# A change to a kernel

A Trainium2 kernel in raw Bass. Each change is traced through the code before it is run; then its result is given, and at the end why.

## The inputs

From the reference program:

~~~python
D_MODEL = 1024
BATCH = 1
SEQ = 512
DEPTH = 1
HEAD_DIM = 64
ATTN_PAIRS = ((128, 1), (512, 4), (2048, 16))
ATTN_GROUPS = 3
ATTN_HEADS_PER_GROUP = 8
ATTN_BLOCK = 64
ROPE_THETA = 10000.0
RET_HEADS = 8
RET_QK_DIM = 64
RET_V_DIM = 128
RET_CHUNK = 128
MOE_GROUPS = 8
MOE_EXPERTS_PER_GROUP = 8
MOE_N_EXPERTS = MOE_GROUPS * MOE_EXPERTS_PER_GROUP
MOE_TOP_K = 2
MOE_HIDDEN = 512
MOE_BLOCK = 128
NORM_EPS = 1e-6
ATTN_W = ATTN_GROUPS * ATTN_HEADS_PER_GROUP * HEAD_DIM
ATTN_OUT_W = ATTN_HEADS_PER_GROUP * HEAD_DIM
RET_QK_W = RET_HEADS * RET_QK_DIM
RET_V_W = RET_HEADS * RET_V_DIM
IN_SPLIT_POINTS = (ATTN_W, 2 * ATTN_W, 3 * ATTN_W,
                   3 * ATTN_W + RET_QK_W, 3 * ATTN_W + 2 * RET_QK_W,
                   3 * ATTN_W + 2 * RET_QK_W + RET_V_W,
                   3 * ATTN_W + 2 * RET_QK_W + 2 * RET_V_W)
IN_W = IN_SPLIT_POINTS[-1] + 2 * D_MODEL
DEPTH_2 = 2
D_MIX = D_MODEL
MLA_HEADS = 4
MLA_NOPE = 128
MLA_ROPE = 64
MLA_V = 128
def setup_inputs(seed=0):
    out = dict(first_inputs(seed))
    for name, value in second_inputs(seed + 1).items():
        if name != "x":
            out[name + "_2"] = value
    return out
def setup_inputs(seed=0):
    import zlib
    import numpy as np
    out = dict(_drawn_inputs(seed))
    spreads = {}
    factors = {'b_branch_gate': 5.31,
     'ret_gn_w': 2.783,
     'moe_b_group': 6.992,
     'moe_b_expert': 3.96,
     'norm_final_w': 2.682,
     'g_qn_2': 8.0,
     'g_kvn_2': 8.0,
     's_pool_2': 8.0,
     'b_mconv_2': 8.0,
     'b_i_2': 64.0,
     'g_mh_2': 8.0,
     'b_fconv_2': 8.0}
    for name, (base, spread) in spreads.items():
        noise = np.random.default_rng([zlib.crc32(name.encode()), seed]).standard_normal(out[name].shape)
        drawn = base * np.exp(spread * noise) if base else spread * noise
        out[name] = __import__('jax').numpy.asarray(drawn.astype(out[name].dtype))
    for name, factor in factors.items():
        out[name] = (out[name] * factor).astype(out[name].dtype)
    return out
~~~

## The kernel

This version passes the check below. Parts that the changes do not touch are left out, as marked.

~~~python
import numpy as np
import concourse.bass as bass
from concourse import mybir
from contextlib import ExitStack
f32 = mybir.dt.float32
i32 = mybir.dt.int32
ALU = mybir.AluOpType
ACT = mybir.ActivationFunctionType
AX = mybir.AxisListType
P = 128
S = 512
T = S // P
D = 1024
KT = D // P
EPS = 1e-6
NEG = -1.0e30
AG, AH, HD = 3, 8, 64
# ... lines 18 to 20 left out
RH, RK, RV = 8, 64, 128
WB = 2 * S - P
WOFF = S - P
CW = 384
class Tick:
# ... lines 26 to 31 left out
    def wait(self, n):
        self.eng.wait_ge(self.sem, n)
# ... lines 34 to 68 left out
    at, out = 0, {}
# ... lines 70 to 89 left out
RET_UNITS = [u for u in UORDER if u[0] == "ret"]
# ... lines 91 to 127 left out
class Space:
    def __init__(self, arena, at=0):
        self.arena, self.at = arena, at
    def __call__(self, *shape):
        n = int(np.prod(shape))
        v = self.arena[:, self.at:self.at + n]
        self.at += n
        assert self.at <= ARENA, self.at
        if len(shape) == 2:
            v = v.rearrange("p (a b) -> p a b", a=shape[0])
        if len(shape) == 3:
            v = v.rearrange("p (a b c) -> p a b c", a=shape[0], b=shape[1])
        return v
# ... lines 141 to 144 left out
    m.arena = arena
    sp = Space(arena)
    m.h = sp(T, D)
    m.aT = sp(KT, S)
# ... lines 149 to 155 left out
    sp = Space(arena, m.free)
    at = sp.at
# ... lines 158 to 163 left out
    m.gnw, m.gate_b, m.half = sp(D), sp(16), sp(1)
    m.ring_at = sp.at
    m.ring = [sp(KT, CW) for _ in range(NSLOT)]
    at = sp.at
# ... lines 168 to 188 left out
    at = sp.at
# ... lines 190 to 233 left out
    return sum(n for _, n, _ in MLOADS[c])
def load_chunk(sp, A, m, G, c):
    n = load_width(c)
    at = KT * P * sum(load_width(i) for i in range(c))
    src = A["w_in"][at:at + KT * P * n].rearrange("(p k n) -> p k n", p=P, k=KT)
    sp.dma_start(m.ring[c % NSLOT][:, :, 0:n], src).then_inc(G[f"w_in{c % NSLOT}"], 16)
def steps_of_chunk(c):
    return [s for s in range(NPROJ) if chunk_no(s) == c]
def first_of_mixer(sp, A, m, G):
    consts = A["consts"]
    cols, _ = const_columns()
# ... lines 245 to 250 left out
    sp.dma_start(m.tabs.rearrange("p a b -> p (a b)"),
                 consts[:, cols["fwd"][0]:cols["fwd"][0] + 3 * WB]).then_inc(G["tables_in"], 16)
# ... lines 253 to 257 left out
    need = Need(sp)
# ... lines 259 to 291 left out
def pe_mixer(nc, pe, m, G, banks):
    need = Need(pe)
    for s in range(NSTEP):
        if s < NPROJ:
# ... lines 296 to 300 left out
            for k in range(KT):
# ... lines 302 to 304 left out
                else:
                    rows = m.aT[:, k, t::4] if kind == "A" and b else m.aT[:, k, tile(t)]
# ... lines 307 to 317 left out
        if u and u[0] == "att":
# ... lines 319 to 323 left out
            for i, (h, g, t, bank, col, ks) in enumerate(ATT_PARTS[part]):
                rows = slice(HD * h, HD * h + HD)
# ... lines 326 to 329 left out
        if u and u[0] == "ret":
            _, hp, k, _ = u
            r, rows = RET_UNITS.index(u), slice(RK * k, RK * k + RK)
# ... lines 333 to 373 left out
def act_mixer(nc, act, A, m, G, banks):
    need = Need(act)
    step = Tick(act, G["act_step"])
    for s in range(NSTEP):
# ... lines 378 to 403 left out
        if s - 1 in ROPES:
# ... lines 405 to 407 left out
            src = banks[2][:, 0:2 * P].rearrange("p (i c) -> p i c", i=2)
            if kind == "A":
                need(G["s_done"], 2 * ATT_BANKS * (a - 1))
                dst = m.qk[a % 2][:, b, :, tile(t)]
            else:
                need(G["rs_done"], 8 * (a - 1))
                dst = m.rqk[a % 2][:, :, tile(t)]
            act.activation(dst, src, ACT.Copy).then_inc(G["qk_ready"], 1)
# ... lines 416 to 437 left out
        if u and u[0] == "att":
# ... lines 439 to 441 left out
            for hs, g, ts, bank, col in ATT_OUT[part]:
                n = HD * len(hs) * len(ts)
                src = banks[bank][:, col:col + n].rearrange("p (t h d) -> p t h d", t=len(ts), h=len(hs))
# ... lines 445 to 459 left out
def dve_mixer(nc, dve, m, G, banks):
    need = Need(dve)
# ... lines 462 to 464 left out
    neg, z, r, r2, s, lo = (m.ls[:, i, :] for i in range(6))
    step.wait(step(dve.tensor_scalar(neg, x, -1.0, None, ALU.mult)))
# ... lines 467 to 469 left out
    step.wait(step(dve.tensor_scalar(r2, z, 2.0, None, ALU.add)))
    step.wait(step(dve.reciprocal(r2, r2)))
    step.wait(step(dve.tensor_tensor(r, z, r2, ALU.mult)))
    step.wait(step(dve.tensor_tensor(r2, r, r, ALU.mult)))
    step.wait(step(dve.tensor_scalar(s, r2, 1.0 / 19, 1.0 / 17, ALU.mult, ALU.add)))
    for k in (15, 13, 11, 9, 7, 5, 3, 1):
        step.wait(step(dve.tensor_tensor(s, s, r2, ALU.mult)))
        step.wait(step(dve.tensor_scalar(s, s, 1.0 / k, None, ALU.add)))
    step.wait(step(dve.tensor_tensor(s, s, r, ALU.mult)))
    dve.scalar_tensor_tensor(m.lg.rearrange("p a b -> p (a b)"), s, -2.0, lo, ALU.mult, ALU.add)\
       .then_inc(G["lg_ready"], 1)
    for sn in range(NSTEP):
# ... lines 482 to 497 left out
        if u and u[0] == "att":
# ... lines 499 to 516 left out
            step.wait(step.n)
# ... lines 518 to 524 left out
        if u and u[0] == "ret":
# ... lines 526 to 529 left out
            for kt in range(T):
                need(G["rs_done"], 4 * r + kt + 1)
                c0 = WOFF - kt * P
# ... lines 533 to 536 left out
        if u and u[0] == "ret":
# ... lines 538 to 541 left out
            step.wait(k)
# ... lines 543 to 549 left out
            step.wait(step.n)
# ... lines 551 to 563 left out
def dve_mix_weights(dve, step, need, m, G, q):
# ... lines 565 to 567 left out
    step.wait(step(dve.tensor_tensor(m.top, tops[0], tops[1], ALU.max)))
    step.wait(step(dve.tensor_tensor(m.top, m.top, tops[2], ALU.max)))
    for g in range(AG):
        ins = dve.tensor_tensor(m.dif[:, g, :].rearrange("p (t h) -> p t h", t=T), tops[g], m.top, ALU.subtract)
# ... lines 572 to 574 left out
def dve_mix(dve, step, need, m, G, q):
# ... lines 576 to 582 left out
    step.wait(n)
    step.wait(step(dve.tensor_tensor(m.sden, m.wden[:, 0, :], m.wden[:, 1, :], ALU.add)))
    step.wait(step(dve.tensor_tensor(m.sden, m.sden, m.wden[:, 2, :], ALU.add)))
    step.wait(step(dve.reciprocal(m.sden, m.sden)))
    step.wait(step(dve.tensor_tensor(m.wden, m.dif, m.sden.unsqueeze(1).broadcast_to([P, AG, T * 2]), ALU.mult)))
# ... lines 588 to 592 left out
    step.wait(n)
    step.wait(step(dve.tensor_tensor(parts[0], parts[0], parts[1], ALU.add)))
    dve.tensor_tensor(y, parts[0], parts[2], ALU.add).then_inc(G["y_done"], 1)
def pool_mixer(nc, pool, A, m, G, y_slots):
    need = Need(pool)
# ... lines 598 to 600 left out
    pool.dma_start(y_slots[MAIN * CAP:, :].rearrange("(p a) (h n) -> p (a h) n", p=P, h=2),
                   zero.unsqueeze(1).broadcast_to([P, MORE * CAP // P * 2, 512])).then_inc(G["y_zeroed"], 16)
    step = Tick(pool, G["pool_step"])
    pool.memset(m.half, -0.5).then_inc(G["pool_step"], 1)
    step.n += 1
    for s in range(NSTEP):
# ... lines 607 to 614 left out
        if u and u[0] == "ret":
# ... lines 616 to 618 left out
            step.wait(step(pool.tensor_tensor(m.dt[r % 2], m.e12[:, 0, :], m.e12[:, 1, :], ALU.mult)))
# ... lines 620 to 622 left out
        if u and u[0] == "ret":
            r, (_, hp, k, _) = RET_UNITS.index(u), u
            need(G["var_ready"], r + 1)
            step.wait(step(pool.tensor_scalar(m.rstd, m.bmv[:, :, 1], EPS, None, ALU.add)))
# ... lines 627 to 632 left out
            step.wait(step(pool.tensor_tensor(m.rn2, m.rn, m.rg[hp % 2][:, :, tile(k)], ALU.mult)))
            w = m.gnw[:, tile(r)].unsqueeze(1).broadcast_to([P, T, RV])
            pool.tensor_tensor(m.y_ret[:, :, tile(r)], m.rn2, w, ALU.mult).then_inc(G["ry_ready"], 1)
def mixer_block(nc, m, G, banks, A, y_slots, by_token):
    with nc.Block() as block:
        @block.sync
        def _(sp):
            consts = A["consts"]
            cols, _ = const_columns()
            def table(dst, name, sem):
                a, n = cols[name]
                sp.dma_start(dst, consts[:, a:a + n]).then_inc(G[sem], 16)
# ... lines 645 to 667 left out
    sp = Space(m.arena, at)
# ... lines 669 to 677 left out
    for _ in range(n):
# ... lines 679 to 683 left out
def norm_block(nc, m, G, banks, v, kind, dst, w, b=None, eps=EPS, nln=0, runs=False, further=None, first=None, weight_in=False):
# ... lines 685 to 787 left out
    at = m.rqk_at
# ... lines 789 to 793 left out
def merge_block(nc, m, G, banks, A):
    merge_memory(m)
    with nc.Block() as block:
# ... lines 797 to 816 left out
        def _(pe):
            for i in range(3 * T):
# ... lines 819 to 821 left out
                src = m.y_att[:, t, :] if k == 0 else m.y_ret[:, t, 512 * (k - 1):512 * k]
# ... lines 823 to 875 left out
CAP = 32
# ... lines 877 to 889 left out
    sp = Space(arena, m.free)
# ... lines 891 to 895 left out
    m.before, m.ones = sp(P), sp(P)
# ... lines 897 to 909 left out
    m.G = sp(T, P)
# ... lines 911 to 915 left out
    at = sp.at
# ... lines 917 to 937 left out
def loads_of_router(sp, m, G, A):
    cols, _ = const_columns()
    consts = A["consts"]
    def load(dst, src):
        sp.dma_start(dst, src, allow_slow_non_contiguous=True).then_inc(G["rw_in"], 16)
# ... lines 943 to 946 left out
    for dst, name in ((m.iota, "iota"), (m.before, "before"), (m.ones, "ones"), (m.piota, "piota")):
        load(dst, consts[:, cols[name][0]:cols[name][0] + cols[name][1]])
    for at in range(WSLOT):
# ... lines 950 to 952 left out
def sp_moe(sp, m, G, A, eb_dram):
    def loads(i, n):
        for x in range(n):
            pp, j = x // 6, x % 6
            sp.wait_ge(G["up_done" if j < 4 else "down_done"], 4 * i + pp + 1)
# ... lines 958 to 967 left out
    with sp.If(n > 0):
        sp.wait_ge(G["up_done"], NE // 2)
# ... lines 970 to 976 left out
def pe_moe(pe, m, G, banks):
# ... lines 978 to 991 left out
        ins = pe.matmul(banks[7][:, 0:NE], m.ones, m.both[:, u, :], start=(u == 0), stop=(u == T - 1))
# ... lines 993 to 1001 left out
    def pair(i, pp, last):
# ... lines 1003 to 1014 left out
        ins.then_inc(G["up_done"], 1)
# ... lines 1016 to 1074 left out
def act_moe(act, m, G, banks, y_slots):
# ... lines 1076 to 1089 left out
    def experts(i, last):
        for pp in range(4):
            h, pr = pp // 2, pp % 2
            act.wait_ge(G["up_done"], 4 * i + pp + 1)
# ... lines 1094 to 1097 left out
            act.activation(m.ht, turned[:, :, 0:2 * CAP], ACT.Copy).then_inc(G["ht_ready"], 1)
            act.wait_ge(G["yo_ready"], 4 * i + pp + 3)
            rows = y_slots[bass.ds(8 * CAP * i + 2 * CAP * pp, 2 * CAP), :]
# ... lines 1101 to 1131 left out
def dve_moe(dve, m, G, banks):
    step = Tick(dve, G["r_step"])
    def do(ins):
        step.wait(step(ins))
    def over(x, n):
        return x.unsqueeze(2).broadcast_to([P, T, n])
    def first(x, top, oh, idx, tmp):
        do(dve.tensor_reduce(top, x, AX.X, ALU.max))
        do(dve.tensor_tensor(tmp, x, over(top, 8), ALU.is_equal))
        i8 = m.iota[:, 0:8].unsqueeze(1).broadcast_to([P, T, 8])
# ... lines 1142 to 1148 left out
        ins = dve.tensor_tensor(m.lg[:, t, :], banks[t][:, 0:NG + NE], m.rb, ALU.add)
        step(ins)
    step.wait(T)
# ... lines 1152 to 1154 left out
    step(dve.tensor_tensor(m.r8[0], gl, over(gmax, 8), ALU.subtract))
    step.wait(step.n)
# ... lines 1157 to 1159 left out
    do(dve.tensor_tensor(pr, el, m.r8[2].unsqueeze(3).broadcast_to([P, T, NG, GE]), ALU.mult))
# ... lines 1161 to 1166 left out
    do(dve.tensor_tensor(m.r1[2], m2, m1, ALU.subtract))
    dve.sem_inc(G["r_exp_in"], 1)
    eid = m.k8[0]
    for k, i in enumerate((i1, i2)):
        do(dve.scalar_tensor_tensor(eid[:, k, :], gidx, float(GE), i, ALU.mult, ALU.add))
        i64 = m.iota[:, 0:NE].unsqueeze(1).broadcast_to([P, T, NE])
        do(dve.tensor_tensor(m.pick[k], i64, over(eid[:, k, :], NE), ALU.is_equal))
    step(dve.tensor_tensor(m.both, m.pick[0], m.pick[1], ALU.add))
    step.wait(step.n)
# ... lines 1176 to 1192 left out
    def picks(width, n0):
        io = m.iota[:, 0:width].unsqueeze(1).broadcast_to([P, T, width])
        for k, g in enumerate((m.G1, m.G)):
            dve.tensor_tensor(g[:, :, 0:width], io,
                              m.yrel[:, k, :].unsqueeze(2).broadcast_to([P, T, width]),
# ... lines 1198 to 1209 left out
    do(dve.tensor_tensor(m.e64[3], m.e64[2], m.e64[1], ALU.subtract))
    for k in range(2):
        do(dve.tensor_tensor(prod, m.pick[k], m.e64[3].unsqueeze(1).broadcast_to([P, T, NE]), ALU.mult))
# ... lines 1213 to 1218 left out
    do(dve.scalar_tensor_tensor(ost, ost, float(MAIN - 1), eid, ALU.add, ALU.subtract))
# ... lines 1220 to 1289 left out
QL, KL, RP = 384, 256, 64
# ... lines 1291 to 1293 left out
DFF = 2816
NJ = DFF // P
# ... lines 1296 to 1299 left out
LSLOT = 3
NLN = 1 + 2 * L2
SLOT = KT * 512
NBLK = T * (T + 1) // 2
def layer_memory(arena):
# ... lines 1305 to 1310 stand in the diff
    m.nw, m.nb = sp(D), sp(D)
    m.lncol = sp(NLN, 2 * KT)
    m.nst, m.nmv = sp(T, 12), sp(T, 2)
    m.nss, m.nve, m.nrs, m.nmr, m.nrms = (sp(T) for _ in range(5))
    m.nhalf2 = sp(1)
    m.raw_at = at = sp.at
    m.raw = sp(T, RAW)
    n = Space(arena, at)
    m.ssb, m.pt = n(NBLK * P), n(NBLK * P)
    at = sp.at
    m.so = sp(T, XH * XD)
    m.fw = Space(arena, at)(D)
    m.trig_at = sp.at
    m.cos, m.sin, m.nsin = (sp(T, HD // 2) for _ in range(3))
    m.trig = Space(arena, m.trig_at)(3 * T * HD // 2)
# ... lines 1326 to 1331 left out
    m.wf = sp(NJ, 4)
# ... lines 1333 to 1339 left out
    at = sp.at
    m.yg = [Space(arena, at + D * i)(D) for i in range(2 * T)]
    m.lT = sp(6, S)
    m.sdx = [Space(arena, at + 1280 * i)(1280) for i in range(2)]
    m.kra, m.krb, m.krr = sp(T, 2, 32), sp(T, 2, 32), sp(T, 2 * RP)
    at = sp.at
    m.xp = Space(arena, at)(T, 256)
# ... lines 1347 to 1353 left out
    at = sp.at
    m.xq = sp(2, 3 + S)
    m.cv = sp(2, S)
    m.hm = Space(arena, at)(T * XH, XD)
    m.hmt = Space(arena, at)(T, XH * XD)
# ... lines 1359 to 1363 left out
    at = sp.at
    m.yp = Space(arena, at)(2, S)
    m.wt = sp(NBLK * P)
    m.ssq, m.rs2, m.rs1 = sp(2, T), sp(2, T), sp(2, T)
    m.mixT = m.aT
    f = Space(arena, m.ff_at)
    m.hidT = f(NJ, S)
    m.ff_gp = f.at
# ... lines 1372 to 1381 stand in the diff
    "l_small": 16 * 9, "lw_in0": 16 * 3, "lw_in1": 16 * 4, "lw_in2": 16 * 2, "l_proj": 34,
    "l_read": 30, "l_pre": 3, "l_latent_rs": 2, "l_latent": 2, "l_kr": 1, "l_turn": 8, "l_turned": 8,
    "l_rope": 4, "l_rot": 4, "l_qturn": 4, "l_qT": 4, "l_gate": 2, "l_gexp": 2, "l_logf": 1,
    "l_cum": 1, "l_a": 1, "l_arow": 1, "l_cm": 1, "l_cmT": 1, "l_pool": 2, "l_poolr": 2, "l_pw": 2,
    "l_pmix": 2, "l_conv": 2, "l_cT": 2, "l_mqk": 4, "l_mqkr": 4, "l_s": 16, "l_negm": 4,
# ... lines 1387 to 1394 stand in the diff
           "n_h", "n_out"]
class At:
    def __init__(self, G, eng, layer):
        self.G, self.eng, self.layer, self.seen = G, eng, layer, {}
    def __call__(self, name, n):
# ... lines 1400 to 1405 left out
        self.eng, self.G, self.seen = eng, G, {}
# ... lines 1407 to 1410 left out
class Own:
# ... lines 1412 to 1417 left out
    def wait(self, n):
        self.eng.wait_ge(self.sem, n)
    def do(self, ins):
        self.wait(self(ins))
# ... lines 1422 to 1436 left out
def log_sigmoid(own, dve, x, tmps, out, exp_in, exp_wait):
    neg, z, r, r2, s, lo = tmps
    own.do(dve.tensor_scalar(neg, x, -1.0, None, ALU.mult))
    own(dve.tensor_scalar(lo, x, 0.0, None, ALU.min))
# ... lines 1441 to 1451 left out
    return dve.scalar_tensor_tensor(out, s, -2.0, lo, ALU.mult, ALU.add)
# ... lines 1453 to 1466 left out
def slot_view(m, i):
    return m.slots[i].rearrange("p (k n) -> p k n", k=KT)
# ... lines 1469 to 1474 left out
def ffn_slot(l, c):
    a, b, s = mixer_slots(l)
    return (s, a, b)[c % 3]
FIRST = ([(t, i) for t in range(T) for i in range(2)],
         [(0, 0), (1, 0), (0, 1), (1, 1), (2, 0), (2, 1), (3, 0), (3, 1)])
def head_rows(h):
    return slice(64 * (h % 2), 64 * (h % 2) + 64)
def ln_rows(sp, m, G, A, v):
# ... lines 1483 to 1485 left out
    if v:
        sp.wait_ge(G["n_h"], T * v)
# ... lines 1488 to 1492 left out
def pe_ln_turn(pe, m, G, banks, ln, v, t):
    ln("n_z", T * v + t + 1)
    for half in range(2):
        for j in range(4):
            ins = pe.transpose(row_banks(banks, v, t)[half][:, tile(j)], m.z[:, t, tile(4 * half + j)], m.ident)
        ins.then_inc(G["n_turn"], 1)
def pe_ln_ready(ln, v, t):
    ln("n_a0", T * v + t + 1)
    ln("n_a1", T * v + t + 1)
# ... lines 1502 to 1505 left out
def act_ln_turned(act, m, G, banks, ln, v, t):
    ln("n_col", 16)
    ln("n_turn", 2 * (T * v + t) + 1)
    for k in range(4):
        ins = act.activation(m.aT[:, k, tile(t)], row_banks(banks, v, t)[0][:, tile(k)], ACT.Identity,
                             scale=m.lncol[:, v, k:k + 1], bias=m.lncol[:, v, KT + k:KT + k + 1])
    ins.then_inc(G["n_a0"], 1)
def dve_ln_turned(dve, m, G, banks, ln, v, t):
    ln("n_col", 16)
    ln("n_turn", 2 * (T * v + t) + 2)
    for k in range(4, KT):
        ins = dve.tensor_scalar(m.aT[:, k, tile(t)], row_banks(banks, v, t)[1][:, tile(k - 4)], m.lncol[:, v, k:k + 1],
                                m.lncol[:, v, KT + k:KT + k + 1], ALU.mult, ALU.add)
    ins.then_inc(G["n_a1"], 1)
def dve_ln_moments(dve, own, m, G, t, ready):
    for i in range(2):
        if ready[i]:
            own.wait(ready[i])
        n = own(dve.bn_stats(m.nst[:, t, 6 * i:6 * i + 6], m.h[:, t, 512 * i:512 * i + 512]))
    own.wait(n)
    own.do(dve.bn_aggr(m.nmv[:, t, :], m.nst[:, t, :]))
    dve.tensor_scalar(m.nve[:, t:t + 1], m.nmv[:, t, 1:2], LN_EPS, None, ALU.add).then_inc(G["n_var"], 1)
def dve_ln_added(dve, own, m, G, banks, ln, need, name, v, t):
    ln("n_h", T * v)
    ready = []
    for half in range(2):
        need(name, 2 * t + half + 1)
        x = m.h[:, t, 512 * half:512 * half + 512]
        ready.append(own(dve.scalar_tensor_tensor(x, x, ALPHA, row_banks(banks, v, t)[half][:, :], ALU.mult, ALU.add)))
# ... lines 1535 to 1542 left out
def pool_ln_rows(pool, own, m, G, ln, v):
    ln("n_w", 32 * (v + 1))
    for t in range(T):
        ln("n_z", T * v + t + 1)
        own.do(pool.tensor_tensor(m.h[:, t, :], m.z[:, t, :], m.nw, ALU.mult))
        pool.tensor_tensor(m.h[:, t, :], m.h[:, t, :], m.nb, ALU.add).then_inc(G["n_h"], 1)
def sp_tables(sp, m, G, A):
    cols, _ = const_columns()
    at, n = {}, 0
    for k, x in later_constants().items():
        at[k] = slice(n, n + x.shape[1])
        n += x.shape[1]
    c2, c = A["consts2"], cols["cos"][0]
    for dst, src in ((m.trig, A["consts"][:, c:c + 3 * T * HD // 2]), (m.causal, c2[:, at["causal"]]),
# ... lines 1557 to 1560 left out
        sp.dma_start(dst, src).then_inc(G["later_in"], 16)
def sp_layer_mixer(sp, need, before, m, G, A, l):
    a, b, c = mixer_slots(l)
    w = A["w_in_2"][l].rearrange("(k p) n -> p k n", p=P)
    def load(name, dst, src):
        sp.dma_start(dst, src, allow_slow_non_contiguous=True).then_inc(G[name], 16)
    if l:
        before(*done(6, 1))
    load("lw_in0", slot_view(m, a)[:, :, 0:QL], w[:, :, 0:QL])
    if l:
        before(*done(6, 3))
    load("lw_in1", slot_view(m, b)[:, :, 0:KL + RP], w[:, :, QL:C_XP])
    load("lw_in1", slot_view(m, b)[:, :, KL + RP:KL + RP + 8], w[:, :, C_IF:C_IF + 8])
# ... lines 1574 to 1584 left out
    for dst, name in ((m.wp, "w_pool_2"), (m.wmq, "w_mq_2"), (m.wmk, "w_mk_2")):
# ... lines 1586 to 1599 left out
def pe_layer_mixer(pe, need, ln, m, G, banks, l):
# ... lines 1601 to 1637 left out
    def turn(x):
        t, part = x // 2, x % 2
# ... lines 1640 to 1643 left out
        for j in range(3):
            src = m.krr[:, t, :] if part and j == 2 else m.raw[:, t, tile(3 * part + j)]
# ... lines 1646 to 1667 left out
        ins = pe.transpose(banks[5][0:XH, tile(t)], m.g[9][:, t, :], m.ident)
# ... lines 1669 to 1671 left out
    for pr in range(2):
        need("l_read", 12)
        for gg in range(2):
            g, rows = 2 * pr + gg, slice(64 * gg, 64 * gg + 64)
# ... lines 1676 to 1688 left out
    for pr in range(2):
        need("l_poolr", pr + 1)
        for gg in range(2):
            rows = slice(64 * gg, 64 * gg + 64)
# ... lines 1693 to 1697 left out
        ins = pe.transpose(banks[4][:, 16 + XH * t:16 + XH * t + XH], m.cm[0:XH, tile(t)],
                           m.ident[0:XH, 0:XH])
# ... lines 1700 to 1711 left out
    for y in range(4):
# ... lines 1713 to 1715 left out
        for hh in range(2):
            rows = slice(64 * hh, 64 * hh + 64)
# ... lines 1718 to 1782 left out
        for half, i in enumerate((a, b)):
# ... lines 1784 to 1806 left out
def act_layer_mixer(act, need, ln, m, G, banks, l):
    for n in range(18):
# ... lines 1809 to 1821 left out
        if n < 8:
            t, i = FIRST[l > 0][n]
            c0, width, lat = ((0, QL, QL), (QL, 328, KL))[i]
# ... lines 1825 to 1828 left out
        elif n < 12:
            act.activation(m.xp[:, n - 8, :], bank[:, 0:256], ACT.Copy).then_inc(G["l_read"], 1)
        elif n < 14:
            act.activation(m.xq[:, n - 12, 3:], bank[:, :], ACT.Copy).then_inc(G["l_read"], 1)
# ... lines 1833 to 1837 left out
    for pr in range(2):
        need("l_pool", pr + 1)
        act.activation(m.yp[:, pr, :], banks[6 + pr][:, :], ACT.Copy).then_inc(G["l_poolr"], 1)
# ... lines 1841 to 1848 left out
    for n in range(22, 26):
        need("l_proj", n + 1)
        act.activation(m.vt[:, n - 22, :], banks[n % 2][:, :], ACT.Copy).then_inc(G["l_read"], 1)
# ... lines 1852 to 1862 left out
    for n in range(26, 34):
        need("l_proj", n + 1)
        dst = m.knT[:, n - 26, :] if n < 30 else m.qnT[:, n - 30, :]
        act.activation(dst, banks[n % 2][:, :], ACT.Copy).then_inc(G["l_read"], 1)
    need("l_gate", 2)
    act.activation(m.g[11], m.g[10], ACT.Exp, scale=-1.0).then_inc(G["l_gexp"], 1)
    for h in range(MH + 1):
# ... lines 1870 to 1877 left out
        if h:
            need("l_pv", h)
            act.activation(m.mixT[:, h - 1, :], banks[3][:, :], ACT.Copy).then_inc(G["l_pvr"], 1)
        if h < MH:
            for i, (b, c, n) in enumerate(((1, 4, 4), (2, 8, 2), (3, 0, 4))):
                need("l_pt", 3 * h + i + 1)
                need("l_pv", h)
                act.activation(m.pt[:, P * c:P * (c + n)], banks[b][:, 0:P * n], ACT.Copy).then_inc(G["l_ptr"], 1)
    for pr, b in ((0, 1), (1, 2)):
        need("l_ret", pr + 1)
        act.activation(m.mixT[:, 6 + pr, :], banks[b][:, :], ACT.Copy).then_inc(G["l_retr"], 1)
def pool_layer_mixer(pool, need, before, own, m, G, l):
# ... lines 1890 to 1894 left out
    for i, width in enumerate((QL, KL)):
        need("l_read", 7 + i)
        own.do(pool.tensor_scalar(m.rs1[:, i, :], m.ssq[:, i, :], 1.0 / width, EPS, ALU.mult, ALU.add))
        pool.tensor_tensor(m.rs2[:, i, :], m.rs1[:, i, :], m.nhalf2.broadcast_to([P, T]), ALU.pow)\
# ... lines 1899 to 1901 left out
    pool.tensor_tensor(m.so, m.so, m.gmh.unsqueeze(1).broadcast_to([P, T, XH * XD]), ALU.mult)\
# ... lines 1903 to 1909 left out
    for h in range(MH):
        need("l_var", h + 1)
        pool.tensor_tensor(m.lrs, m.lve, m.nhalf2.broadcast_to([P, T]), ALU.pow).then_inc(G["l_rs"], 1)
def dve_layer_mixer(dve, need, own, m, G, banks):
# ... lines 1914 to 1916 left out
    for i, (c0, width) in enumerate(((0, QL), (QL, KL))):
        need("l_latent_rs", i + 1)
        x = m.raw[:, :, c0:c0 + width]
        dve.tensor_tensor(x, x, m.rs2[:, i, :].unsqueeze(2).broadcast_to([P, T, width]), ALU.mult)\
           .then_inc(G["l_latent"], 1)
    x = m.raw[:, :, QL + KL:QL + KL + RP].rearrange("p t (two d) -> p t two d", two=2)
    own(dve.tensor_tensor(m.kra, x, m.cos.unsqueeze(2).broadcast_to([P, T, 2, 32]), ALU.mult))
# ... lines 1924 to 1929 left out
    own(dve.tensor_tensor(gi, m.raw[:, :, 704:708], m.gb[:, 0:4].unsqueeze(1).broadcast_to([P, T, 4]), ALU.add))
    own.do(dve.tensor_tensor(x, m.raw[:, :, 708:712], m.gb[:, 4:8].unsqueeze(1).broadcast_to([P, T, 4]), ALU.add))
    log_sigmoid(own, dve, x, m.g[0:6], m.g[7], lambda ins: ins.then_inc(G["l_gate"], 1),
                lambda: need("l_gexp", 1)).then_inc(G["l_logf"], 1)
    def turned(x):
        t, part = x // 2, x % 2
        need("l_turn", x + 1)
        dve.tensor_tensor(m.lT[:, 3 * part:3 * part + 3, tile(t)],
                          banks[2 + part][:, 0:3 * P].rearrange("p (a c) -> p a c", a=3),
                          m.gain6[:, 3 * part:3 * part + 3].unsqueeze(2).broadcast_to([P, 3, P]),
# ... lines 1940 to 1959 left out
    dve.tensor_tensor(a, gi, b, ALU.subtract).then_inc(G["l_a"], 1)
# ... lines 1961 to 1967 left out
    for t in range(T):
# ... lines 1969 to 1972 left out
        cos = m.cos[:, t, :].unsqueeze(1).unsqueeze(1).broadcast_to([P, 4, 2, 32])
        sin = m.sin[:, t, :].unsqueeze(1).broadcast_to([P, 4, 32])
        nsin = m.nsin[:, t, :].unsqueeze(1).broadcast_to([P, 4, 32])
# ... lines 1976 to 1983 left out
    def head_moments(h):
        for t in range(T):
            n = own(dve.bn_stats(m.lst[:, t, :], m.hm[:, XH * t + h, :]))
        own.wait(n)
        for t in range(T):
            n = own(dve.bn_aggr(m.lmv[:, t, :], m.lst[:, t, :]))
        own.wait(n)
        dve.tensor_scalar(m.lve, m.lmv[:, :, 1], LN_EPS, None, ALU.add).then_inc(G["l_var"], 1)
    def head_normed(h):
        need("l_sg", 1)
        need("l_rs", h + 1)
        for t in range(T):
            x = m.hm[:, XH * t + h, :]
            n = own(dve.tensor_scalar(x, x, m.lmv[:, t, 0:1], m.lrs[:, t:t + 1], ALU.subtract, ALU.mult))
        own.wait(n)
        x = g4(m.hm)[:, :, h, :]
        dve.tensor_tensor(x, x, m.so[:, :, XD * h:XD * h + XD], ALU.mult).then_inc(G["l_mo"], 1)
    def recurrent_out(h):
# ... lines 2002 to 2007 left out
        dve.tensor_tensor(g4(m.hm)[:, :, h, :], x[:, :, 0:XD], d.unsqueeze(2).broadcast_to([P, T, XD]),
# ... lines 2009 to 2012 left out
    for h in range(MH + 1):
        if h < MH:
            need("l_cmb", h + 1)
            need("l_sd", h)
            for st in range(T):
                w = S - P * st
                ins = dve.scalar_tensor_tensor(m.wt[:, sd_at(st):sd_at(st) + w], banks[6][:, P * st:],
                                               a[:, st, h:h + 1], m.wmask[:, 0:w], ALU.subtract, ALU.max)
            ins.then_inc(G["l_wd"], 1)
            need("l_pt", 3 * h)
            for i, t in enumerate(QORDER):
# ... lines 2024 to 2028 left out
            own.wait(n)
# ... lines 2030 to 2053 left out
def sp_ffn(sp, need, m, G, A, l):
    up = A["w_up_2"][l].rearrange("(k p) n -> p k n", p=P)
    down = A["w_down_2"][l].rearrange("(k p) n -> p k n", p=P)
    for c in range(14):
# ... lines 2058 to 2061 left out
        else:
            need("f_a", 2 * (c - 3) + 2)
        s = ffn_slot(l, c)
        if c < 11:
            v = slot_view(m, s)
            sp.dma_start(v[:, :, 0:256], up[:, :, 256 * c:256 * c + 256]).then_inc(G[f"f_in{c % 3}"], 16)
            sp.dma_start(v[:, :, 256:512], up[:, :, DFF + 256 * c:DFF + 256 * c + 256])\
              .then_inc(G[f"f_in{c % 3}"], 16)
        else:
# ... lines 2071 to 2079 stand in the diff
    return 16 * sum(2 if i < 11 else 1 for i in range(c % 3, c + 1, 3))
NPAIR = NJ // 2
KE = 10
SEVEN = (
    (((0, 0), "+", (0, 1)), ((1, 1),), ((0, 0, "-"), (0, 1, "+"))),
    (((0, 0),), ((0, 1), "-", (1, 1)), ((0, 1, "+"), (1, 1, "+"))),
    (((0, 1), "-", (1, 1)), ((1, 0), "+", (1, 1)), ((0, 0, "+"),)),
    (((1, 1),), ((1, 0), "-", (0, 0)), ((0, 0, "+"), (1, 0, "+"))),
    (((0, 0), "+", (1, 1)), ((0, 0), "+", (1, 1)), ((0, 0, "+"), (1, 1, "+"))),
    (((1, 0), "-", (0, 0)), ((0, 0), "+", (0, 1)), ((1, 1, "+"),)),
    (((1, 0), "+", (1, 1)), ((0, 0),), ((1, 0, "+"), (1, 1, "-"))))
SUMMED_A = [i for i, x in enumerate(SEVEN) if len(x[0]) > 1]
SUMMED_B = [i for i, x in enumerate(SEVEN) if len(x[1]) > 1]
# ... lines 2093 to 2100 stand in the diff
    return (4, 6, 2, 0)[i % 4]
def added(i, u):
    return 2 * sum(len(x[2]) for x in SEVEN[:i]) + (u + 1) * len(SEVEN[i][2])
def hid_rows(m, p, half, parity):
    return m.hidT[:, 2 * p + parity, 2 * P * half:2 * P * half + 2 * P]
# ... lines 2106 to 2127 stand in the diff
        for part in (slice(0, 3 * P), slice(3 * P, S)) if j == 0 else (slice(0, S),):
            if part.start:
                pe_ln_turn(pe, m, G, banks, ln, 2 * l + 1, 3)
                pe_ln_ready(ln, 2 * l + 1, 3)
            for half, name, free in ((1, "f_g", "f_gcopy"), (0, "f_a", "f_hid")):
                need(free, j - 1)
                for k in range(KT):
                    c0 = 256 * half + P * (j % 2)
                    ins = pe.matmul(banks[2 * (j % 2) + half][:, part], w[:, k, c0:c0 + P], m.aT[:, k, part],
# ... lines 2137 to 2142 stand in the diff
        if len(x) > 1:
            g = NPAIR * SUMMED_A.index(i) + n
            need("f_as", g + 1)
            rows = m.asum[g % len(m.asum)]
        else:
            need("f_hid", 2 * p + 2)
# ... lines 2149 to 2155 stand in the diff
            weights = down_weights(m, l, p, *w[0])
        ins = pe.matmul(banks[seven_banks(i) + u][:, :], rows[:, tile(u)], weights,
                        start=(n == 0), stop=(n == NPAIR - 1))
        if n == NPAIR - 1:
# ... lines 2160 to 2168 stand in the diff
        for n in range(NPAIR if i < 6 else NBOTH):
            for u in range(2):
                product(i, n, u)
        if i == 5 and l + 1 < L2:
            need("f_evac", added(3, 1))
            pe_ln_turn(pe, m, G, banks, ln, 2 * l + 2, 0)
    if l + 1 < L2:
        need("f_evac", added(4, 1))
        pe_ln_turn(pe, m, G, banks, ln, 2 * l + 2, 1)
    for u in range(2):
        for n in range(NBOTH, NPAIR):
            product(6, n, u)
# ... lines 2181 to 2212 stand in the diff
    for i in SUMMED_B:
        a, op, b = SEVEN[i][1]
        for n, p in enumerate(pairs(i)):
            if i == SUMMED_B[-1] and n == 8:
                for t in range(2):
                    pool_ln_power(pool, m, G, ln, 2 * l + 2, t)
            if g >= len(m.bsum):
                o = g - len(m.bsum)
                need(*done(SUMMED_B[o // NPAIR], o % NPAIR))
            need_weights(need, p)
            pool.tensor_tensor(m.bsum[g % len(m.bsum)], down_weights(m, l, p, *a), down_weights(m, l, p, *b), SIGN[op])\
                .then_inc(G["f_bs"], 1)
# ... lines 2225 to 2227 left out
def dve_hid_sums(dve, need, m, G, i, ns):
    a, op, b = SEVEN[i][0]
    for n in ns:
        p = pairs(i)[n]
        g = NPAIR * SUMMED_A.index(i) + n
        need("f_hid", 2 * p + 2)
        if g >= len(m.asum):
            o = g - len(m.asum)
            need(*done(SUMMED_A[o // NPAIR], o % NPAIR))
        elif g >= 4:
            need("f_a", NJ)
        dve.tensor_tensor(m.asum[g % len(m.asum)], hid_rows(m, p, *a), hid_rows(m, p, *b), SIGN[op])\
           .then_inc(G["f_as"], 1)
def dve_down(dve, need, own, ln, m, G, banks, l):
    v = 2 * l + 2
    every = range(NPAIR)
    before = {}
    def add(i, u):
        need("f_down", 2 * i + u + 1)
        n = added(i, u) - len(SEVEN[i][2])
        for half, c, sign in SEVEN[i][2]:
            t = 2 * half + u
            x = m.h[:, t, 512 * c:512 * c + 512]
            if (t, c) in before:
                need("f_evac", before[t, c])
                ins = dve.tensor_tensor(x, x, banks[seven_banks(i) + u][:, :], SIGN[sign])
            else:
                ins = dve.scalar_tensor_tensor(x, x, ALPHA, banks[seven_banks(i) + u][:, :], ALU.mult, SIGN[sign])
            ins.then_inc(G["f_evac"], 1)
            n += 1
            before[t, c] = n
    def moments(t):
        need("f_evac", max(before[t, 0], before[t, 1]))
        dve_ln_moments(dve, own, m, G, t, (0, 0))
    def last(t):
# ... lines 2263 to 2265 left out
        own.do(dve.scalar_tensor_tensor(x, x, m.nmv[:, t, 0:1], m.nw, ALU.subtract, ALU.mult))
# ... lines 2267 to 2273 left out
    ln("n_h", T * v)
    dve_hid_sums(dve, need, m, G, 0, every[4:])
    for i in (0, 1):
        for u in range(2):
            add(i, u)
        if i == 0:
            dve_hid_sums(dve, need, m, G, 2, every)
    for u in range(2):
        add(2, u)
    dve_hid_sums(dve, need, m, G, 4, every)
    for u in range(2):
        add(3, u)
    dve_hid_sums(dve, need, m, G, 5, every)
# ... lines 2287 to 2289 left out
    dve_hid_sums(dve, need, m, G, 6, every[:6])
    finish(0, 1)
    dve_hid_sums(dve, need, m, G, 6, every[6:])
# ... lines 2293 to 2310 left out
    before = None
    for l in range(L2):
        need = At(G, sp, l)
        sp_layer_mixer(sp, need, before, m, G, A, l)
        sp_ffn(sp, need, m, G, A, l)
        before = need
# ... lines 2317 to 2321 left out
    ln = Need2(pe, G)
# ... lines 2323 to 2325 left out
        need = At(G, pe, l)
# ... lines 2327 to 2329 left out
    ln = Need2(act, G)
# ... lines 2331 to 2341 left out
        need = At(G, act, l)
# ... lines 2343 to 2352 left out
def pool_layers(pool, m, G, y_slots):
    ln = Need2(pool, G)
# ... lines 2355 to 2359 left out
    own = Own(pool, G["l_pl"], G["own_counts"])
# ... lines 2361 to 2366 left out
    before = None
    for l in range(L2):
        need = At(G, pool, l)
        pool_layer_mixer(pool, need, before, own, m, G, l)
        for t in range(T):
            pool_ln_power(pool, m, G, ln, 2 * l + 1, t)
        for i in range(2):
# ... lines 2374 to 2379 stand in the diff
        before = need
def dve_layers(dve, m, G, banks):
    ln = Need2(dve, G)
    own = Own(dve, G["l_dve"], G["own_counts"])
    def combine(t, k):
# ... lines 2385 to 2388 left out
    def mean_square(t):
        ln("n_sq", t + 1)
        dve.tensor_scalar(m.nss[:, t:t + 1], m.nss[:, t:t + 1], 1.0 / D, EPS, ALU.mult, ALU.add)\
# ... lines 2392 to 2413 left out
    for l in range(L2):
        need = At(G, dve, l)
        dve.wait_ge(G["later_in"], 16 * 7 * (l + 1))
        dve_layer_mixer(dve, need, own, m, G, banks)
        for t in range(T):
            dve_ln_added(dve, own, m, G, banks, ln, need, "l_out", 2 * l + 1, t)
            if t:
                dve_ln_turned(dve, m, G, banks, ln, 2 * l + 1, t - 1)
            dve_ln_shift(dve, m, G, ln, 2 * l + 1, t)
        dve_ln_turned(dve, m, G, banks, ln, 2 * l + 1, 3)
        dve_ffn(dve, need, own, m, G, banks)
        dve_down(dve, need, own, ln, m, G, banks, l)
def layers_block(nc, m, G, banks, A, y_slots, out):
    with nc.Block() as block:
        @block.sync
        def _(sp):
            sp_layers(sp, m, G, A, out)
        @block.tensor
        def _(pe):
# ... lines 2433 to 2443 left out
def program(nc, A, outs):
    ctx = ExitStack()
    with ctx:
        arena = ctx.enter_context(nc.sbuf_tensor("arena", [P, ARENA], f32))
        banks = [ctx.enter_context(nc.psum_tensor(f"bank{i}", [P, 512], f32)) for i in range(8)]
        G = {n: ctx.enter_context(nc.semaphore(n)) for n in NORM_SEMS + ["ident_in", "later_in", "sent", "y_zeroed"]}
        G["norm_w_at"] = G["pool_at"] = G["dve_at"] = 0
        y_slots = nc.dram_tensor("y_slots", ((MAIN + MORE) * CAP, D), f32, kind="Internal").ap()
        own = take(nc, G, [f"x_in{t}" for t in range(T)] + MIXER_SEMS + MERGE_SEMS)
# ... lines 2453 to 2473 left out
    own = ExitStack()
    for n in names:
        G[n] = own.enter_context(nc.semaphore(n))
# ... lines 2477 to 2482 left out
def host_layout(inputs):
    a = {k: np.ascontiguousarray(v) for k, v in inputs.items()}
    def cols(x):
        n, f = x.shape[1:]
        return np.ascontiguousarray(x.reshape(-1, n, f // P, P).transpose(0, 3, 2, 1))
    a["gain_cols"] = np.concatenate([cols(a["g_qn_2"][:, None])[..., 0], cols(a["g_kvn_2"][:, None])[..., 0]], 2)
    a["w_in"] = by_load(a["w_in"][0])
    a["gate_bias"] = np.concatenate([a["b_i_2"], a["b_f_2"]], 1)
    a["mconv_cols"] = cols(np.concatenate([a["w_mconv_2"], a["b_mconv_2"][:, None]], 1))
    a["fconv_cols"] = cols(np.concatenate([a["w_fconv_2"], a["b_fconv_2"][:, None]], 1))
    a["s_pool_cols"] = cols(a["s_pool_2"][:, None])[..., 0]
    rows = [(a["ln0_g_2"], a["ln0_b_2"])]
    for l in range(L2):
        rows += [(a["ln1_g_2"][l], a["ln1_b_2"][l]), (a["ln2_g_2"][l], a["ln2_b_2"][l])]
    a["ln_cols"] = cols(np.stack([np.concatenate([g, b])[None] for g, b in rows]))[..., 0].transpose(1, 0, 2)
# ... lines 2498 to 2502 left out
def kernel(**inputs):
# ... lines 2504 to 2508 left out
    out = nc.dram_tensor("out", (1, S, D), f32, kind="ExternalOutput").ap()
# ... lines 2510 to 2512 left out
~~~

## The check

Each version is built for the chip and then run in the instruction-level simulator with its race detector on. The run must end, and the outputs must be finite and agree with the reference within bounds. A version can fail by a data race, a semaphore race, a deadlock, NaN or inf, wrong values, a read of memory that it has not written, or a refusal by the build. The simulator fills memory that was never written with NaN and refuses most reads of bytes that still belong to an earlier tile. The race detector takes semaphore waits and drains, with what follows from them, as order. Queue order serves between TensorE's matmuls and transposes, except in the row-tile case below; on another engine it does not order a compute instruction's write after an earlier compute instruction's read, whatever the distance. It also counts as data races, when nothing orders them, two engines on one PSUM bank and 32-partition quadrant, reads included; two matmuls from different row tiles of one tiling mode into one bank and quadrant; and two Pool instructions in which different Q7 cores both read or both write the same 16 partitions, the cores being counted from each operand's start partition. A wait on an engine's compute instruction covers its earlier compute instructions. Most reads of SBUF or PSUM bytes last written under another tensor's name are refused, padding included.

## Change 1, to the kernel above

~~~diff
--- before.py
+++ after.py
@@ -1305,6 +1305,7 @@
     m = persistent(arena)
     sp = Space(arena, m.free)
     at = sp.at
+    m.z_at = at
     m.z = sp(T, D)
     n = Space(arena, at)
     m.qnT, m.knT = n(MH, S), n(MH, S)
@@ -1372,10 +1373,12 @@
     m.gp = [f(2 + S) for _ in range(2)]
     m.gconv = [f(S) for _ in range(2)]
     m.gs = [f(S) for _ in range(2)]
+    m.wsum = [Space(arena, m.z_at + S * i)(KT // 2, P) for i in range(8)]
     m.bsum = [Space(arena, m.ff_gp + S * i)(S) for i in range(6)]
     m.asum = [f(2 * P) for _ in range(4)] + [m.aT[:, k, 2 * P:] for k in range(KT)]
     raw = Space(arena, m.raw_at)
-    m.wd = [raw(7, D), f(3, D)]
+    m.tsum = [Space(arena, m.raw_at + D * i)(KT // 2, 2 * P) for i in range(5)]
+    m.wd = [raw(5, D), raw(2, D), f(3, D)]
     assert raw.at <= m.slots_at
     return m
 LAYER_COUNTS = {
@@ -1387,8 +1390,8 @@
     "l_exp": 16, "l_sc": 4, "l_pt": 12, "l_ptr": 12, "l_pv": 4, "l_pvr": 4, "l_cmb": 4, "l_ms": 12,
     "l_wd": 4, "l_we": 4, "l_sd": 4, "l_pv2": 4, "l_hm": 4, "l_var": 4, "l_rs": 4,
     "l_sg": 1, "l_mo": 4, "l_ret": 2, "l_retr": 2, "l_out": 8,
-    "f_in0": 16 * 9, "f_in1": 16 * 9, "f_in2": 16 * 7, "f_e": 32, "f_zero": 1, "f_g": 22, "f_a": 22, "f_gcopy": 22,
-    "f_conv": 22, "f_silu": 22, "f_hid": 22, "f_down": 14, "f_down_k": 70, "f_as": 55, "f_bs": 55, "f_evac": 24,
+    "f_in0": 16 * 9, "f_in1": 16 * 9, "f_in2": 16 * 7, "f_e": 48, "f_zero": 1, "f_g": 62, "f_a": 22, "f_gcopy": 42,
+    "f_conv": 22, "f_silu": 22, "f_hid": 22, "f_down": 14, "f_down_k": 70, "f_as": 55, "f_ts": 5, "f_bs": 155, "f_evac": 24,
 }
 STEPS2 = ["l_dve", "l_pl"]
 LN_SEMS = ["n_w", "n_col", "n_sq", "n_rvar", "n_rpow", "n_var", "n_pow", "n_nmr", "n_z", "n_turn", "n_a0", "n_a1",
@@ -2071,9 +2074,12 @@
             k = KE + 4 * (c - 11)
             v = m.slots[s].rearrange("p (k n) -> p k n", n=D)
             sp.dma_start(v, down[:, k:k + 4, :]).then_inc(G[f"f_in{c % 3}"], 16)
+            if c == 13:
+                need("f_a", NJ)
+                sp.dma_start(m.wd[0], down[:, 5:KE, :]).then_inc(G["f_e"], 16)
         if c == 4:
-            sp.dma_start(m.wd[0], down[:, 0:7, :]).then_inc(G["f_e"], 16)
-            sp.dma_start(m.wd[1], down[:, 7:KE, :]).then_inc(G["f_e"], 16)
+            sp.dma_start(m.wd[1], down[:, 0:2, :]).then_inc(G["f_e"], 16)
+            sp.dma_start(m.wd[2], down[:, 2:5, :]).then_inc(G["f_e"], 16)
         if c == 8:
             ln_rows(sp, m, G, A, 2 * l + 2)
 def ffn_in(c):
@@ -2093,8 +2099,25 @@
 SIGN = {"+": ALU.add, "-": ALU.subtract}
 LAST_PAIRS = (5, 6, 9, 10, 7, 8, 0, 1, 2, 3, 4)
 NBOTH = 6
+PAIRS = (0, 1, 5, 6, 7, 8, 9, 10, 2, 3, 4)
 def pairs(i):
-    return LAST_PAIRS if i == 6 else tuple(range(NPAIR))
+    return LAST_PAIRS if i == 6 else PAIRS
+NPLAIN = 2
+UP = (1, 3, 0, 5, 2, 6, 4)
+UP_SUMMED = [i for i in UP if len(SEVEN[i][1]) > 1]
+def up_banks(j):
+    return 0 if j % 2 else 4
+def up_done(j, b):
+    if b == 3:
+        return "f_a", j + 1
+    return "f_g", (NPLAIN + 3 * (j - NPLAIN) + b + 1 if j >= NPLAIN else j + 1)
+def copied(j, part):
+    return NPLAIN + 2 * (j - NPLAIN) + part + 1 if j >= NPLAIN else j + 1
+def up_weights(m, l, j, parity, half):
+    c0 = 256 * half + P * (j % 2)
+    return slot_view(m, ffn_slot(l, j // 2))[:, 4 * parity:4 * parity + 4, c0:c0 + P]
+def up_rows(m, half, parity):
+    return m.aT[:, 4 * parity:4 * parity + 4, 2 * P * half:2 * P * half + 2 * P]
 def done(i, n):
     return ("f_down", 2 * i + 2) if n == NPAIR - 1 else ("f_down_k", (NPAIR - 1) * i + n + 1)
 def seven_banks(i):
@@ -2106,22 +2129,24 @@
 def down_weights(m, l, p, parity, half):
     k = 2 * p + parity
     cols = slice(512 * half, 512 * half + 512)
-    if k < 7:
-        return m.wd[0][:, k, cols]
+    if k < 2:
+        return m.wd[1][:, k, cols]
+    if k < 5:
+        return m.wd[2][:, k - 2, cols]
     if k < KE:
-        return m.wd[1][:, k - 7, cols]
+        return m.wd[0][:, k - 5, cols]
     v = m.slots[ffn_slot(l, 11 + (k - KE) // 4)].rearrange("p (k n) -> p k n", n=D)
     return v[:, (k - KE) % 4, cols]
 def need_weights(need, p):
     if p < KE // 2:
-        need("f_e", 32)
+        need("f_e", 32 if p < 2 else 48)
     else:
         c = 11 + (2 * p - KE) // 4
         need(f"f_in{c % 3}", ffn_in(c))
 def pe_ffn(pe, need, ln, m, G, banks, l):
     for t in range(3):
         pe_ln_ready(ln, 2 * l + 1, t)
-    for j in range(NJ):
+    for j in range(NPLAIN):
         c = j // 2
         need(f"f_in{c % 3}", ffn_in(c))
         w = slot_view(m, ffn_slot(l, c))
@@ -2137,6 +2162,31 @@
                                     start=(k == 0), stop=(k == KT - 1))
                 if part.stop == S:
                     ins.then_inc(G[name], 1)
+    def up_product(j, n):
+        i = UP[n]
+        x, w, _ = SEVEN[i]
+        if len(x) > 1:
+            need("f_ts", SUMMED_A.index(i) + 1)
+            rows = m.tsum[SUMMED_A.index(i)]
+        else:
+            rows = up_rows(m, *x[0])
+        if len(w) > 1:
+            g = len(UP_SUMMED) * (j - NPLAIN) + UP_SUMMED.index(i)
+            need("f_bs", g + 1)
+            weights = m.wsum[g % len(m.wsum)]
+        else:
+            weights = up_weights(m, l, j, *w[0])
+        out = banks[up_banks(j) + n // 2][:, 256 * (n % 2):256 * (n % 2) + 256]
+        for k in range(KT // 2):
+            ins = pe.matmul(out, weights[:, k, :], rows[:, k, :], start=(k == 0), stop=(k == KT // 2 - 1))
+        if n % 2 or n == 6:
+            ins.then_inc(G[up_done(j, n // 2)[0]], 1)
+    for j in range(NPLAIN, NJ):
+        need(f"f_in{(j // 2) % 3}", ffn_in(j // 2))
+        if j > NPLAIN:
+            need("f_hid", j - 1)
+        for n in range(len(UP)):
+            up_product(j, n)
     def product(i, n, u):
         p = pairs(i)[n]
         x, w, _ = SEVEN[i]
@@ -2149,7 +2199,7 @@
             rows = hid_rows(m, p, *x[0])
         if len(w) > 1:
             g = NPAIR * SUMMED_B.index(i) + n
-            need("f_bs", g + 1)
+            need("f_bs", len(UP_SUMMED) * (NJ - NPLAIN) + g + 1)
             weights = m.bsum[g % len(m.bsum)]
         else:
             need_weights(need, p)
@@ -2160,9 +2210,9 @@
             ins.then_inc(G["f_down"], 1)
         elif u:
             ins.then_inc(G["f_down_k"], 1)
+    need("f_hid", NJ - 1)
     for i in range(len(SEVEN)):
         if i == 2:
-            need("f_gcopy", NJ)
             need("f_hid", NJ)
         if i >= 4:
             need("f_evac", added(i - 4, 1))
@@ -2181,32 +2231,76 @@
 def act_ffn(act, need, m, G, banks):
     for j in range(NJ + 1):
         if j < NJ:
-            need("f_g", j + 1)
+            need(*up_done(j, 0))
             need("f_conv", j - 1)
-            act.activation(m.gp[j % 2][:, 2:], banks[2 * (j % 2) + 1][:, :], ACT.Copy).then_inc(G["f_gcopy"], 1)
+            if j < NPLAIN:
+                act.activation(m.gp[j % 2][:, 2:], banks[2 * (j % 2) + 1][:, :], ACT.Copy).then_inc(G["f_gcopy"], 1)
+            else:
+                for part, dst in enumerate((m.gp[j % 2][:, 2:], m.hidT[:, j, :])):
+                    src = banks[up_banks(j)][:, 256 * part:256 * part + 256]
+                    act.activation(dst.rearrange("p (a b) -> p a b", a=2), src.unsqueeze(1).broadcast_to([P, 2, 256]),
+                                   ACT.Copy).then_inc(G["f_gcopy"], 1)
         if j:
             need("f_conv", j)
             need("f_hid", j - 2)
             act.activation(m.gs[(j - 1) % 2], m.gconv[(j - 1) % 2], ACT.Silu).then_inc(G["f_silu"], 1)
 def dve_ffn(dve, need, own, m, G, banks):
+    for i, x in enumerate(SUMMED_A):
+        p, op, q = SEVEN[x][0]
+        dve.tensor_tensor(m.tsum[i], up_rows(m, *p), up_rows(m, *q), SIGN[op]).then_inc(G["f_ts"], 1)
     need("f_zero", 1)
-    for j in range(NJ + 1):
-        if j == 10:
-            dve_hid_sums(dve, need, m, G, 0, range(4))
-        if j < NJ:
-            gc, gp = m.gconv[j % 2], m.gp[j % 2]
-            need("f_gcopy", j + 1)
-            need("f_silu", j - 1)
-            own.do(dve.tensor_scalar(gc, gp[:, 0:S], m.wf[:, j, 0:1], m.wf[:, j, 3:4], ALU.mult, ALU.add))
-            own.do(dve.scalar_tensor_tensor(gc, gp[:, 1:1 + S], m.wf[:, j, 1:2], gc, ALU.mult, ALU.add))
-            dve.scalar_tensor_tensor(gc, gp[:, 2:2 + S], m.wf[:, j, 2:3], gc, ALU.mult, ALU.add)\
-               .then_inc(G["f_conv"], 1)
-        if j:
-            i = j - 1
-            need("f_a", i + 1)
-            need("f_silu", i + 1)
-            dve.tensor_tensor(m.hidT[:, i, :], banks[2 * (i % 2)][:, :], m.gs[i % 2], ALU.mult)\
-               .then_inc(G["f_hid"], 1)
+    def hidden(j):
+        need("f_silu", j + 1)
+        if j < NPLAIN:
+            need("f_a", j + 1)
+            a = banks[2 * (j % 2)][:, :]
+        else:
+            a = m.hidT[:, j, :]
+        dve.tensor_tensor(m.hidT[:, j, :], a, m.gs[j % 2], ALU.mult).then_inc(G["f_hid"], 1)
+    for j in range(NJ):
+        gc, gp = m.gconv[j % 2], m.gp[j % 2]
+        need("f_gcopy", copied(j, 0))
+        if j >= NPLAIN:
+            if j == 15:
+                dve_hid_sums(dve, need, m, G, 0, range(4))
+            hidden(j - 1)
+            b1, b2, b3 = (banks[up_banks(j) + b] for b in (1, 2, 3))
+            lo, hi = slice(0, 256), slice(256, S)
+            g, a = gp[:, 2:], m.hidT[:, j, :]
+            need("f_gcopy", copied(j, 1))
+            need(*up_done(j, 1))
+            own(dve.tensor_tensor(g, g, b1[:, :], ALU.add))
+            n = own(dve.tensor_tensor(a[:, lo], a[:, lo], b1[:, lo], ALU.subtract))
+            need(*up_done(j, 2))
+            own.wait(n)
+            own(dve.tensor_tensor(g[:, hi], g[:, hi], b2[:, hi], ALU.subtract))
+            n = own(dve.tensor_tensor(a, a, b2[:, :], ALU.add))
+            need(*up_done(j, 3))
+            own.wait(n)
+            own(dve.tensor_tensor(g[:, hi], g[:, hi], b3[:, lo], ALU.add))
+            own.do(dve.tensor_tensor(a[:, lo], a[:, lo], b3[:, lo], ALU.add))
+        need("f_silu", j - 1)
+        own.do(dve.tensor_scalar(gc, gp[:, 0:S], m.wf[:, j, 0:1], m.wf[:, j, 3:4], ALU.mult, ALU.add))
+        own.do(dve.scalar_tensor_tensor(gc, gp[:, 1:1 + S], m.wf[:, j, 1:2], gc, ALU.mult, ALU.add))
+        dve.scalar_tensor_tensor(gc, gp[:, 2:2 + S], m.wf[:, j, 2:3], gc, ALU.mult, ALU.add).then_inc(G["f_conv"], 1)
+        if 0 < j < NPLAIN:
+            hidden(j - 1)
+    hidden(NJ - 1)
+def pool_up(pool, need, ln, m, G, l):
+    v = 2 * l + 1
+    ln("n_turn", 2 * T * (v + 1))
+    ln("n_h", T * (v + 1))
+    g = 0
+    for j in range(NPLAIN, NJ):
+        need(f"f_in{(j // 2) % 3}", ffn_in(j // 2))
+        for i in UP_SUMMED:
+            a, op, b = SEVEN[i][1]
+            if g >= len(m.wsum):
+                o = g - len(m.wsum)
+                need(*up_done(NPLAIN + o // len(UP_SUMMED), UP.index(UP_SUMMED[o % len(UP_SUMMED)]) // 2))
+            pool.tensor_tensor(m.wsum[g % len(m.wsum)], up_weights(m, l, j, *a), up_weights(m, l, j, *b), SIGN[op])\
+                .then_inc(G["f_bs"], 1)
+            g += 1
 def pool_down(pool, need, ln, m, G, l):
     need("f_hid", NJ)
     g = 0
@@ -2374,6 +2468,7 @@
             ins = pool.memset(m.gp[i][:, 0:2], 0.0)
         ins.then_inc(G["f_zero"], 1)
         pool_ln_rows(pool, own, m, G, ln, 2 * l + 1)
+        pool_up(pool, need, ln, m, G, l)
         pool_down(pool, need, ln, m, G, l)
         if l + 1 < L2:
             pool_ln_rows(pool, own, m, G, ln, 2 * l + 2)
~~~

### Trace

1. Hunks in order.
   - Memory: `m.z_at` names the start of `m.z`. `m.wsum` is 8 slots of 512 floats on `m.z`. `m.tsum` is 5 slots of 1024 floats at `m.raw_at`. `m.wd` becomes raw(5), raw(2), f(3).
   - Counts: `f_e` 48, `f_g` 62, `f_gcopy` 42, `f_ts` 5, `f_bs` 155.
   - `sp_ffn`: `m.wd[1]` and `m.wd[2]` load at c == 4, and `m.wd[0]` loads at c == 13 after `need("f_a", NJ)`.
   - Helpers: `PAIRS`, `UP`, `up_banks`, `up_done`, `copied`, `up_weights`, `up_rows`.
   - `down_weights` and `need_weights` follow the new split.
   - `pe_ffn`: the plain form for j 0 and 1, then `up_product` seven times per j. The `f_bs` target is offset, and the `f_gcopy` wait is replaced by `f_hid`.
   - `act_ffn`: two broadcast copies per j from 2 on. `dve_ffn`: five `tsum` writes at its head, then the combination of products. `pool_up` writes `wsum`.

2. Spaces. `wsum` takes 8*512 = 4096 floats, the size of `sp(T, D)`. `tsum` takes 5*1024 = 5120, exactly `raw(5, D)`. The raw part stays 7*D as before, so the assert sees the same value.

3. Counts. Summed weights are i = 1..5, so `UP_SUMMED` is (1,3,5,2,4) and `f_bs` is 5*20 + 55 = 155. `f_g` is 2 + 3*20 = 62, `f_gcopy` is 2 + 2*20 = 42, and `f_a` is 2 + 20 = 22. `SUMMED_A` is (0,2,4,5,6), so `f_ts` is 5. `f_e` is three DMAs, 48. All match the table.

4. Is the algebra right? Bank 0 holds P1|P3, bank 1 P0|P5, bank 2 P2|P6, bank 3 P4.
   - The gate starts as P1,P1 and a starts as P3,P3.
   - After b1: g = P1+P0 | P1+P5, a lo = P3-P0.
   - After b2: g hi loses P6, a = P3-P0+P2 | P3+P6.
   - After b3: g hi and a lo gain P4.
   - `SEVEN` asks for (0,1)=P0+P1, (1,1)=P1+P4+P5-P6, (0,0)=-P0+P2+P3+P4, (1,0)=P3+P6. The values agree. Two groups share a bank one after the other, and `start` clears bits but not data, as the PSUM page of the Trainium skill says, so the finished left half survives.

5. PSUM reuse. j=2 writes banks 4..7, whose layer-norm readers are covered by `pe_ln_ready(ln, 2 * l + 1, 3)` at j=0. j=3 writes banks 0..3 after `need("f_hid", 2)`, so hidden 0 and 1 are done. j=4 waits for `f_hid` 3, whose product on DVE follows the waits for `f_g` and `f_a` of j=2 and its reads of banks 4..7. At j=21 the wait is `f_hid` 20, and `need("f_hid", NJ - 1)` precedes the down products. These hold.

6. Progress. At j=2 DVE waits `f_gcopy` 3, then runs `hidden(1)`, which needs `f_silu` 2. ACT gives that in its j=2 trip after the copies, which need PE's first bank of j=2 and `f_conv` 1 from DVE's trip 0. PE's j=3 then needs `f_hid` 2, which `hidden(1)` gives. At j=15 `dve_hid_sums` for pairs 0,1,5,6 needs `f_hid` up to 14, which hidden(13) of trip 14 supplied. No cycle appears.

7. `wsum` over `z`. `pool_up` waits `n_turn` 2*T*(v+1), so PE has finished reading `z`, and `n_h` T*(v+1), so Pool's own reads are finished. Slot reuse at g=8 waits for product g=0 through `up_done(2, 0)`. For g=99, o=91 gives j=20, i=3, also bank 0. Closed by those waits.

8. The head of `dve_ffn`. The new lines are `for i, x in enumerate(SUMMED_A):` and `dve.tensor_tensor(m.tsum[i], up_rows(m, *p), up_rows(m, *q), SIGN[op])`. They read `m.aT` in all eight k chunks, with columns 0:256 for half 0 and 256:512 for half 1. Who writes those bytes? ACT writes k 0..3 in `act_ln_turned` and increments `n_a0`. DVE writes k 4..7 in `dve_ln_turned` and increments `n_a1`.

9. Are tiles 0..2 covered? DVE's last wait beforehand is in `dve_ln_turned(..., 3)`: `ln("n_turn", 2 * (T * v + t) + 2)` with t=3. PE makes that increment in `pe_ln_turn(..., 3)` inside j=0, after `pe_ln_ready` for t = 0, 1, 2. So both `n_a0` and `n_a1` of tiles 0..2 are ordered before DVE passes. `tsum[0]`, from (0,0)+(0,1), touches only tiles 0 and 1 and is sound.

10. Is tile 3 covered? `tsum[1]`, for i=2, is (0,1)-(1,1), and (1,1) reads `aT[:, 4:8, 256:512]`. Tile 3 of that was written by the four `tensor_scalar` instructions directly before on DVE, and no wait for `n_a1` follows them. The Vector page of the Trainium skill says the DRAIN after each op does not make a same-engine read after write safe, and that a semaphore removes the stale read.

11. `tsum[3]`, for i=5, is (1,0)-(0,0) and reads `aT[:, 0:4, 256:512]`. ACT writes tile 3 of it after `n_turn` 2*(T*v+3)+1, and signals `n_a0` T*v+4. No DVE line between `dve_ln_turned(..., 3)` and these sums waits for `n_a0`. `need("f_zero", 1)` comes after the sums, and it is Pool's signal anyway. PE has `pe_ln_ready(..., 3)`, but DVE waits on nothing PE issues after it. The ACT write and the DVE read are therefore unordered. `tsum[2]` reads tile 3 of (1,1), and `tsum[4]` reads tile 3 of both parities.

12. Other places. The new `m.wd[0]` load over `tsum` waits `f_a` 22, PE's last up product, which covers PE's reads. The `f_e` wait of 32 now shares a semaphore with a third DMA that is issued on `f_a` 22. Whether a mix of increments could meet 32, a possible semaphore race much later in the layer, was not traced.

13. Weighing. The `aT` reads of tile 3 in step 10 and step 11 are unordered on every schedule and come at the start of the first FFN. The `f_e` matter comes later. The forecast is a data race on `m.aT` between ACT's (and DVE's own) tile 3 writes and the `tsum` sums.

Verdict before the run: it fails with a data race (chance of passing: 4 in 100).

### Result

The version failed with a data race.

~~~text
RaceCondition: Single-core race (core 0)
READ(arena) without proper synchronization with prior op WRITE(arena) which is DVE instruction #1216, but this READ is only synchronized with DVE instructions through #1215.
Prior Instruction I-12042 : DVE TensorScalarPtr wait:S[n_turn]>=16 out=[dt.float32@arena_set+6528:[[53208, 128], [1, 128]]] in=[dt.float32@bank3_set:[[512, 128], [1, 128]], dt.float32@arena_set+14500:[[53208, 128], [1, 1]], dt.float32@arena_set+14508:[[53208, 128], [1, 1]]] op0=AluOpType.mult reverse0=False op1=AluOpType.add reverse1=False apply_transpose=False is_tensor_scalar_addr=False is_scalar_tensor_tensor=False is_tensor_tensor_scan=False negate_second_output=False 
Current Instruction I-12047 : DVE TensorTensor out=[dt.float32@arena_set+15661:[[53208, 128], [1, 1024]]] in=[dt.float32@arena_set+6144:[[53208, 128], [512, 4], [1, 256]], dt.float32@arena_set+6400:[[53208, 128], [512, 4], [1, 256]]] op=AluOpType.subtract  update:S[f_ts]++1
~~~

## Trying a fix

Step 10 found this race: the write at +6528 is `aT` chunk 4, tile 3, from `dve_ln_turned`, and the read from +6144 and +6400 is `tsum[1]`, with no `n_a1` wait between. Step 11's `n_a0` gap needs the same cure; for step 12's shared `f_e` the patch adds a wait for its first 32 before the third DMA.

~~~diff
--- before.py
+++ after.py
@@ -2077,4 +2077,5 @@
             if c == 13:
                 need("f_a", NJ)
+                need("f_e", 32)
                 sp.dma_start(m.wd[0], down[:, 5:KE, :]).then_inc(G["f_e"], 16)
         if c == 4:
@@ -2517,4 +2518,6 @@
             dve_ln_shift(dve, m, G, ln, 2 * l + 1, t)
         dve_ln_turned(dve, m, G, banks, ln, 2 * l + 1, 3)
+        ln("n_a0", T * (2 * l + 2))
+        ln("n_a1", T * (2 * l + 2))
         dve_ffn(dve, need, own, m, G, banks)
         dve_down(dve, need, own, ln, m, G, banks, l)
~~~

Both targets equal T*v+4 for v = 2*l+1, so all tiles of `aT` are ordered before the sums. ACT and DVE make these increments without anything from `dve_ffn`, so no cycle arises. The SP wait puts the third `f_e` DMA after both counted ones; neither count changes. The remaining risk is an overlap of `tsum`, which is written earlier than the old `m.wd[0]` load, with left-out tiles beyond `m.raw`, or rounding in the seven-product form. Chance of passing: 77 in 100.

The patched version passed the check.

The run confirms that the patched lines pass the check; it was not run on a chip. The `n_a0` and `n_a1` waits cure the race and keep all of the change. `tsum[0]` reads only tiles 0 and 1, so it gives up its overlap with ACT's tile 3 writes. The `f_e` wait is not part of that cure. The forecast's doubt about left-out tiles was a guess.

## Why change 1 failed

For the detector a DVE read needs a wait or an explicit drain that covers the earlier write, on DVE or on ACT, directly or through other waits; the check text names waits and drains, with what follows from them, as order, and the Trainium skill's VectorE page says that the DRAIN after each op does not make a read after write safe on one engine. Before the change only PE, behind `pe_ln_ready`, read these layer norm rows in the feed-forward part. DVE only reused columns 256:512 as `m.asum` slots after `need("f_a", NJ)`.

On a chip the reported pair is probably harmless: the same page measured that one intervening DVE op removes the stale read, and four stand between. That is a measurement, not a guarantee. ACT against DVE has no order at all and could do harm.

The trace in hindsight. Steps 10 and 11 decided it: step 10 named the reported pair, and step 11's ACT race is real by the printed lines, though the failing run stopped before reporting it.

Step 5 rested on `row_banks`, which is left out, and the patched version's pass agrees with it. Step 12's doubt was never shown as a fault by a run. The patched version has a direct wait that orders the third DMA after the 32 counted increments.

To carry over. When a new instruction reads a buffer that another consumer had read until then, check that the read is ordered after every producer's last write, including its own engine's, by a wait or drain, directly or through a chain of waits. The old consumer's waits help only where such a chain reaches the new reader, as for tiles 0 to 2 in step 9.
